# A change to a kernel

A Trainium2 kernel in raw Bass. Each change is traced through the code before it is run; then its result is given, and at the end why.

## The inputs

From the reference program:

~~~python
D_MODEL = 1024
BATCH = 1
SEQ = 256
DEPTH = 2
EXPAND = 2
MIX_W = EXPAND * D_MODEL
A_W = MIX_W // 2
B_W = MIX_W - A_W
POOL_WINDOWS = (2, 4, 8, 16)
POOL_GROUPS = len(POOL_WINDOWS)
POOL_CH = A_W // POOL_GROUPS
CONV_K = 31
IN0_W = A_W + 2 * B_W + MIX_W
HEAD_DIM = 64
N_HEADS = D_MODEL // HEAD_DIM
ATT_W = N_HEADS * HEAD_DIM
IN1_W = 4 * ATT_W
MOBA_BLOCK = 256
MOBA_TOPK = 3
Q_CHUNK = 32
N_EVEN = (DEPTH + 1) // 2
N_ODD = DEPTH // 2
EPS = 1e-6
kernel_name = "hybrid_pool_conformer_moba_block"
_drawn_inputs = setup_inputs
def setup_inputs(seed: int = 0) -> dict:
    key = jax.random.key(seed)
    ks = jax.random.split(key, 20)
    f32 = jnp.float32
    nrm = lambda k, shape, scale: jax.random.normal(k, shape, f32) * scale
    return {
        "x": nrm(ks[0], (BATCH, SEQ, D_MODEL), 1.0),
        "norm0_g": 1.0 + nrm(ks[1], (N_EVEN, D_MODEL), 0.05),
        "w_in0": nrm(ks[2], (N_EVEN, D_MODEL, IN0_W), D_MODEL ** -0.5),
        "pool_w": nrm(ks[3], (N_EVEN, POOL_GROUPS, POOL_CH, POOL_CH), POOL_CH ** -0.5),
        "pool_scale": 1.0 + nrm(ks[4], (N_EVEN, A_W), 0.1),
        "conv_w": nrm(ks[5], (N_EVEN, CONV_K, B_W), CONV_K ** -0.5),
        "conv_b": nrm(ks[6], (N_EVEN, B_W), 0.02),
        "cnorm_g": 1.0 + nrm(ks[7], (N_EVEN, B_W), 0.05),
        "cnorm_b": nrm(ks[8], (N_EVEN, B_W), 0.02),
        "w_out0": nrm(ks[9], (N_EVEN, MIX_W, D_MODEL), 0.5 * MIX_W ** -0.5),
        "norm1_g": 1.0 + nrm(ks[10], (N_ODD, D_MODEL), 0.05),
        "w_in1": nrm(ks[11], (N_ODD, D_MODEL, IN1_W), D_MODEL ** -0.5),
        "q_norm_g": 1.0 + nrm(ks[12], (N_ODD, HEAD_DIM), 0.05),
        "k_norm_g": 1.0 + nrm(ks[13], (N_ODD, HEAD_DIM), 0.05),
        "w_out1": nrm(ks[14], (N_ODD, ATT_W, D_MODEL), 0.5 * ATT_W ** -0.5),
    }
def setup_inputs(seed=0):
    import zlib
    import numpy as np
    out = dict(_drawn_inputs(seed))
    spreads = {}
    factors = {'norm0_g': 3.293,
     'pool_scale': 3.115,
     'conv_b': 8.0,
     'cnorm_g': 7.703,
     'cnorm_b': 8.0,
     'norm1_g': 6.1,
     'q_norm_g': 8.0,
     'k_norm_g': 8.0}
    for name, (base, spread) in spreads.items():
        noise = np.random.default_rng([zlib.crc32(name.encode()), seed]).standard_normal(out[name].shape)
        drawn = base * np.exp(spread * noise) if base else spread * noise
        out[name] = __import__('jax').numpy.asarray(drawn.astype(out[name].dtype))
    for name, factor in factors.items():
        out[name] = (out[name] * factor).astype(out[name].dtype)
    return out
~~~

## The kernel

This version passes the check below. Parts that the changes do not touch are left out, as marked.

~~~python
from contextlib import ExitStack
import concourse.bass as bass
from concourse import mybir
F32 = mybir.dt.float32
F32R = mybir.dt.float32r
ALU = mybir.AluOpType
ACT = mybir.ActivationFunctionType
AX_X = mybir.AxisListType.X
P = 128
S = 256
D = 1024
KD = D // P
TT = S // P
HEADS, DH = 16, 64
TAPS = 31
PAD = TAPS - 1
EPS = 1e-6
UNIT = 2048
# ... lines 19 to 22 left out
BG = [2 * i for i in range(4)]
BV = [2 * i + 1 for i in range(4)]
A = [8 + g for g in range(4)]
ZB = [12 + i for i in range(4)]
PW = 16
ZA = [17 + i for i in range(4)]
OA = [21 + i for i in range(4)]
OB = [25 + i for i in range(4)]
Z1 = [29 + i for i in range(4)]
KU = [33, 39]
QU = [35, 41]
VU = [37, 43]
# ... lines 35 to 42 stand in the diff
GQ, GK = 48, 49
CW = 50
NV = CW + KD * TAPS
IC = 0
DIST = IC + 4 * 15
IDN = DIST + 384
QSC = IDN + P
# ... lines 50 to 55 stand in the diff
        return n
    pair, second = divmod(n - PAIRS[0], 2)
# ... lines 58 to 67 stand in the diff
    return released(before[-1]) if before else None
def pairs_cut(units, i):
    return sum(1 for n in units[:i] if n not in NATIVE)
STEPS = 48
# ... lines 72 to 75 left out
    gap, to_turn, to_values, first = PAIR_TIMES[octet]
    scores = [gap * i + first + octet * VAL_STEP for i in range(4)]
    return scores, [s + to_turn for s in scores], [s + to_values for s in scores]
PAIR_TIMES = (8, 7, 11, 3), (6, 6, 10, 13)
# ... lines 80 to 96 stand in the diff
        dve += 0.75 * (n - A[0]) + 1.0
    if n in ZB or n - 1 in ZA:
        dve, act = dve + 0.8, act + 0.6
    if n in BG or n in A or n in ZB or n in ZA:
        act += 0.6
    if n in (ZB[0], PW):
# ... lines 103 to 111 stand in the diff
        dve, act = slot_work(n)
        length = 6.9 if n in NATIVE else 5.75
        dve_time = min(dve_time, 2.0) + DVE_SHARE * length - dve
        act_time = min(act_time, 2.0) + ACT_SHARE * length - act
        while dve_time > 0 or n == OA[0]:
# ... lines 117 to 125 stand in the diff
                dve_time, act_time = dve_time - 0.61, act_time - 0.8
                last.update({c: count for c in tiles})
            else:
                for c in tiles:
                    count += 1
# ... lines 131 to 145 stand in the diff
        def sb(name, shape, dt=F32):
            return ctx.enter_context(nc.sbuf_tensor(name, shape, dt))
        def sem(name):
            return ctx.enter_context(nc.semaphore(name))
        raw = sb("raw", [P, RAW, UNIT])
        w_hi = sb("w_hi", [P, CUT, UNIT], F32R)
        w_lo = sb("w_lo", [P, CUT, UNIT], F32R)
        yb_hi, yb_lo = [w[:, CUT - 1, :].rearrange("p (c t) -> p c t", c=KD) for w in (w_hi, w_lo)]
# ... lines 154 to 158 left out
        with nc.sbuf_tensor("side_ring", [P, SIDE, 2, 2, S], F32) as side_ring:
            pass
        ya_lo = sb("ya_lo", [P, KD, S], F32R)
        side_v = sb("side_v", [P, SIDE, 2, 2, S])
# ... lines 163 to 166 left out
        ones = sb("ones", [P, P])
# ... lines 168 to 180 left out
        U = part(KD * (PAD + S)).rearrange("p (c t) -> p c t", c=KD)
        V = part(KD * S).rearrange("p (c t) -> p c t", c=KD)
        SZ = part(2 * KD * S).rearrange("p (c t) -> p c t", c=2 * KD)
        YP = part(KD * S).rearrange("p (c t) -> p c t", c=KD)
        SG = part(2 * S)
        AP = part(2 * (APAD + S)).rearrange("p (c t) -> p c t", c=2)
# ... lines 187 to 190 left out
        PR = SZ[:, 0:KD, :]
        H0 = SZ[:, KD:2 * KD, :]
        SQ = YP
# ... lines 194 to 211 left out
        bank = [ctx.enter_context(nc.psum_tensor(f"bank{i}", [P, 512], F32)) for i in range(8)]
        TR, SC, PV = bank[4], (bank[5], bank[6]), bank[7]
        x_in = [sem(f"x_in{i}") for i in range(2)]
        vec_in, const_in, stored = sem("vec_in"), sem("const_in"), sem("stored")
# ... lines 216 to 221 stand in the diff
        root_ready, rinv_ready = sem("root_ready"), sem("rinv_ready")
        h_ready, hhi_ready, hlo_ready = sem("h_ready"), sem("hhi_ready"), sem("hlo_ready")
        late = sem("late")
        side_ready = [sem(f"side_ready{i}") for i in range(SIDE)]
        side_added = [[sem(f"side_added{i}{chain}") for chain in range(2)] for i in range(SIDE)]
        sig_ready, u_ready = sem("sig_ready"), sem("u_ready")
        a_ready, win, pooled, phi_ready, plo_ready = (
            sem("a_ready"), sem("win"), sem("pooled"), sem("phi_ready"), sem("plo_ready"))
# ... lines 230 to 235 stand in the diff
        sz1_ready = sem("sz1_ready")
        qk_sq, qk_ss, qk_sr, qk_si, qk_normed = (
            sem("qk_sq"), sem("qk_ss"), sem("qk_sr"), sem("qk_si"), sem("qk_normed"))
        qk_turned, qk_out, v_out = sem("qk_turned"), sem("qk_out"), sem("v_out")
        scored, neg_ready, exped, rden_ready, prob_ready = (
            sem("scored"), sem("neg_ready"), sem("exped"), sem("rden_ready"), sem("prob_ready"))
        p_turned, p_out, pv_done, oz_ready, ozhi_ready, ozlo_ready = (
            sem("p_turned"), sem("p_out"), sem("pv_done"), sem("oz_ready"), sem("ozhi_ready"), sem("ozlo_ready"))
# ... lines 244 to 249 stand in the diff
        def _(sp):
            for i in range(2):
                sp.dma_start(X[:, 4 * i:4 * i + 4, :], xT[:, 4 * i:4 * i + 4, :]).then_inc(x_in[i], 16)
            for n in range(NU):
                m = n - RAW
# ... lines 255 to 262 stand in the diff
            for m in range(4):
                sp.wait_ge(x_updated, 4 + m + 1)
                sp.dma_start(out[:, 2 * m:2 * m + 2, :], X[:, 2 * m:2 * m + 2, :]).then_inc(stored, 16)
            sp.wait_ge(stored, 64)
        @block.gpsimd
        def _(pool):
            nc.gpsimd.memset(ones[:, :], 1.0 / D).then_inc(ones_set, 1)
            nc.gpsimd.memset(eps[:, :], EPS).then_inc(ones_set, 1)
            nc.gpsimd.memset(mhalf[:, :], -0.5).then_inc(pads_set, 1)
            nc.gpsimd.memset(U[:, :, 0:PAD], 0.0).then_inc(pads_set, 1)
# ... lines 273 to 275 left out
            nc.gpsimd.tensor_tensor(qscale[:, :], C_[:, QSC:QSC + KD], column(GQ).to_broadcast([P, KD]),
                                    ALU.mult).then_inc(qs_set, 1)
            pool.wait_ge(pads_set, 3)
            for n in range(BG[1], OA[0]):
                for pair, item in side_items(n):
                    if item > 1:
                        pool.wait_ge(side_ready[pair], item + 1)
                        if item > 3:
# ... lines 284 to 289 stand in the diff
                pool.wait_ge(qk_sr, r + 1)
                nc.gpsimd.tensor_tensor(si[:, r % 2, :], sr[:, r % 2, :], mhalf[:, :], ALU.pow).then_inc(qk_si, 1)
        @block.scalar
        def _(act):
            def cut_hi(n, parts=(0, 1)):
                if n >= NU or n in NATIVE:
                    return
                act.wait_ge(raw_in[n % RAW], 16 * (n // RAW + 1))
                if slot_free(n):
# ... lines 299 to 304 stand in the diff
                act.wait_ge(rms_sum, n)
                nc.scalar.activation(root[:, :], source[:, 0:S], ACT.Sqrt, bias=eps[:, 0:1]).then_inc(root_ready, 1)
            primings = 0
            def prime(func):
# ... lines 309 to 315 left out
            def late_gate(layer, i, dst, func, done):
                act.wait_ge(late, layer + i + 1)
# ... lines 318 to 325 left out
            take_root(bank[4], 1)
            prime(ACT.Sigmoid)
            cut_hi(1, (0,))
            high_h(0, 0)
            high_h(0, 1)
            cut_hi(1, (1,))
            high_h(0, 2)
            high_h(0, 3)
            cut_hi(2)
            cut_hi(CUTS[2])
            late_gate(0, 0, SG[:, :], ACT.Sigmoid, sig_ready)
            def side_product(pair, item):
                if item > 3:
                    act.wait_ge(side_added[pair][item % 2], 16 * (item // 2 - 1))
                to = (side_ring if item > 1 else side_v)[:, pair, item % 2, :, :]
                k = side_taps(pair)[item]
                for i, c in enumerate(CONV_PAIRS[pair]):
# ... lines 343 to 352 stand in the diff
                        act.wait_ge(ya_ready, i + 1)
                        nc.scalar.copy(ya_hi[:, 2 * i:2 * i + 2, :], SZ[:, 2 * i:2 * i + 2, :]).then_inc(yahi_ready, 1)
                if n in ZB:
                    g = n - ZB[0]
                    act.wait_ge(pooled, g + 1)
                    nc.scalar.copy(yb_hi[:, 2 * g:2 * g + 2, :], YP[:, 2 * g:2 * g + 2, :]).then_inc(phi_ready, 1)
# ... lines 359 to 382 stand in the diff
                    g = n - A[0]
                    act.wait_ge(unit_done, n + 1)
                    if g == 0:
                        act.wait_ge(pads_set, 3)
                    else:
                        act.wait_ge(pooled, g)
                    nc.scalar.copy(AP[:, :, APAD:APAD + S],
                                   bank[n % 4][:, :].rearrange("p (c t) -> p c t", c=2)).then_inc(a_ready, 1)
                if n in ZB or n in ZA:
                    i = n - ZB[0] if n in ZB else n - ZA[0]
                    c = (KD if n in ZB else 0) + 2 * i
                    act.wait_ge(unit_done, n + 1)
                    nc.scalar.activation(SZ[:, c:c + 2, :], bank[n % 4][:, :].rearrange("p (c t) -> p c t", c=2),
                                         ACT.Silu).then_inc(sz_ready, 1)
                if n == PW:
                    act.wait_ge(unit_done, n + 1)
                    act.wait_ge(plo_ready, 4)
                    for e in range(KD):
                        nc.scalar.mul(YP[:, e, :], bank[4 + e // 2][:, S * (e % 2):S * (e % 2) + S],
                                      column(PS + e)).then_inc(yp_ready, 1)
            act.wait_ge(ya_ready, 4)
# ... lines 404 to 410 stand in the diff
            prime(ACT.Silu)
            for m in range(5):
                for c in (2 * m, 2 * m + 1) if m < 4 else ():
                    act.wait_ge(normed, m + 1)
                    nc.scalar.activation(V[:, c, :], V[:, c, :], ACT.Silu, bias=column(CBETA + c),
# ... lines 416 to 421 stand in the diff
            prime(ACT.Sqrt)
            for m in range(4):
                act.wait_ge(x_updated, m + 1)
                square(2, m, X)
                high_h(1, m)
            cut_hi(Z1[1])
            take_root(bank[0], 3)
            cut_hi(Z1[2])
            for m in range(4):
                high_h(2, m)
            cut_hi(Z1[3])
            def head_exp(h):
                for t, (a, b) in enumerate(((0, 128), (128, 384))):
# ... lines 435 to 437 left out
                    nc.scalar.activation(prob[:, h % 2, a:b], neg[:, h % 2, a:b], ACT.Exp, scale=-1.0,
                                         bias=nmax[:, h % 2, t:t + 1],
# ... lines 440 to 459 left out
            for i, n in enumerate(Z1):
                if i > 1:
                    cut_hi(n + 2)
# ... lines 463 to 465 left out
                else:
                    act.wait_ge(unit_done, n + 1)
                    nc.scalar.activation(to, bank[n % 4][:, :].rearrange("p (c t) -> p c t", c=2),
                                         ACT.Silu).then_inc(sz1_ready, 1)
            def qk_squares(n, octet, isq):
                for t in range(TT):
                    r = 4 * octet + 2 * isq + t
                    act.wait_ge(unit_done, n + t + 1)
                    if r >= 1:
                        act.wait_ge(qk_ss, r)
                    nc.scalar.activation(sq1[:, :], bank[(n + t) % 4][:, :], ACT.Square,
                                         scale=DH ** -0.5).then_inc(qk_sq, 1)
            def qk_turn_out(octet, isq, half):
                act.wait_ge(qk_turned, 4 * octet + 2 * isq + half + 1)
                if isq:
                    act.wait_ge(qs_set, 1)
                for c in (2 * half, 2 * half + 1):
                    a = 4 * octet + c
                    nc.scalar.mul((qT if isq else kT)[:, octet, c, :], TR[:, (c % 2) * S:(c % 2) * S + S],
                                  qscale[:, a:a + 1] if isq else column(GK)).then_inc(qk_out, 1)
            def value_out(octet):
                n = VU[octet]
                for t in range(TT):
                    act.wait_ge(unit_done, n + t + 1)
                    nc.scalar.copy(vv[:, octet, t, :], bank[(n + t) % 4][:, :]).then_inc(v_out, 1)
            for octet in range(2):
                for u, n in enumerate((KU[octet], QU[octet], VU[octet])):
                    for i in range(16):
                        s = 16 * u + i
                        for half in range(2):
                            if s == KT_AT[half]:
                                qk_turn_out(octet, 0, half)
                            if s == QT_AT[half]:
                                qk_turn_out(octet, 1, half)
                        attention_step(s + STEPS * (octet - 1))
                        if i in CUT_HI_AT:
                            cut_hi(n + 2 + CUT_HI_AT.index(i))
# ... lines 503 to 506 left out
            for s in range(STEPS, STEPS + 40):
                attention_step(s)
                if s == STEPS + 2:
                    cut_hi(O1[2])
                if s == STEPS + 6:
                    cut_hi(O1[3])
# ... lines 513 to 519 stand in the diff
                    dve.wait_ge(hi_cut, 2 * s + half + 1)
                    nc.vector.tensor_tensor(halves(w_lo, cut_slot(n), half), halves(raw, n % RAW, half),
                                            halves(w_hi, cut_slot(n), half).bitcast(F32), ALU.subtract).then_inc(lo_cut, 1)
            def gained(layer, m):
                for c in (2 * m, 2 * m + 1):
                    last = nc.vector.tensor_scalar((H0, H)[layer][:, c, :], X[:, c, :], column((G0, G1)[layer] + c), None, ALU.mult)
# ... lines 526 to 531 left out
            folds = 0
            def fold(group, pairs):
                nonlocal folds
                steps = ((0, 4, 4), (0, 2, 2), (0, 1, 1)) if pairs == 4 else ((0, 2, 2), (0, 4, 2))
                for i, (a, b, n) in enumerate(steps):
                    if pairs == 4 and i == 0:
                        dve.wait_ge(sq_ready, 4 * group + 4)
                    elif pairs == 3:
                        dve.wait_ge(sq_ready, 4 * group + i + 2)
                    if i:
                        dve.wait_ge(folded, folds)
                    nc.vector.tensor_tensor(SQ[:, a:a + n, :], SQ[:, a:a + n, :], SQ[:, b:b + n, :],
                                            ALU.add).then_inc(folded, 1)
                    folds += 1
# ... lines 546 to 558 left out
            def scale_late(layer, i, dst):
                n = EARLY[layer][i]
                dve.wait_ge(unit_done, n + 1)
                nc.vector.tensor_tensor(dst, bank[n % 4][:, :].rearrange("p (c t) -> p c t", c=2),
                                        rinv[:, :].unsqueeze(1).to_broadcast([P, 2, S]), ALU.mult).then_inc(late, 1)
# ... lines 564 to 580 left out
            cut_lo(2)
            scale_late(0, 0, SG2)
            def window_sums(g):
                width = WINDOWS[g]
                dve.wait_ge(a_ready, g + 1)
                src = AP
                count = sum(lv + 2 for lv in range(g))
                for lv in range(g + 1):
# ... lines 589 to 591 left out
                    if lv:
                        dve.wait_ge(win, count + lv)
                    nc.vector.tensor_tensor(dst[:, :, lo:APAD + S], src[:, :, lo:APAD + S],
                                            src[:, :, lo - shift:APAD + S - shift], ALU.add).then_inc(win, 1)
                    src = dst
                dve.wait_ge(win, count + g + 1)
                F = width - 1
                inv = C_[:, IC + 15 * g:IC + 15 * g + F].unsqueeze(1).to_broadcast([P, 2, F])
                nc.vector.scalar_tensor_tensor(YP[:, 2 * g:2 * g + 2, F:S], src[:, :, APAD + F:APAD + S], 1.0 / width,
# ... lines 601 to 603 left out
                nc.vector.tensor_tensor(FX[:, :, 0:F], src[:, :, APAD:APAD + F], inv, ALU.mult).then_inc(win, 1)
                dve.wait_ge(win, count + g + 2)
                nc.vector.tensor_tensor(YP[:, 2 * g:2 * g + 2, 0:F], FX[:, :, 0:F], AP[:, :, APAD:APAD + F],
                                        ALU.subtract).then_inc(pooled, 1)
            def taps(n):
                for tiles, k, product, ready, _ in CONV_PLAN.get(n, ()):
                    c = tiles[0]
                    if ready:
                        dve.wait_ge(tap, ready)
                    else:
                        dve.wait_ge(first_tap, tiles[-1] + 1)
                    if k is None:
                        pair, chain = divmod(product, 2)
                        dve.wait_ge(side_added[pair][chain], 16 * ((SIDE_ITEMS - chain + 1) // 2 - 1))
                        nc.vector.tensor_tensor(V[:, c:c + 2, :], V[:, c:c + 2, :], side_v[:, pair, chain, :, :],
                                                ALU.add).then_inc(tap, 1)
                    elif product is None:
                        nc.vector.scalar_tensor_tensor(V[:, c, :], U[:, c, k:k + S], column(CW + TAPS * c + k),
# ... lines 622 to 632 stand in the diff
                    nc.vector.tensor_tensor(V[:, 2 * m:2 * m + 2, :], V[:, 2 * m:2 * m + 2, :],
# ... lines 634 to 641 stand in the diff
                    dve.wait_ge(sig_ready, i + 1)
# ... lines 643 to 648 stand in the diff
                    g = n - ZB[0]
                    dve.wait_ge(phi_ready, g + 1)
                    nc.vector.tensor_tensor(yb_lo[:, 2 * g:2 * g + 2, :], YP[:, 2 * g:2 * g + 2, :],
                                            yb_hi[:, 2 * g:2 * g + 2, :].bitcast(F32), ALU.subtract).then_inc(plo_ready, 1)
                if m in ZA:
                    i = m - ZA[0]
                    dve.wait_ge(sz_ready, 4 + i + 1)
                    dve.wait_ge(yp_ready, 2 * i + 2)
                    nc.vector.tensor_tensor(SZ[:, 2 * i:2 * i + 2, :], SZ[:, 2 * i:2 * i + 2, :],
# ... lines 658 to 671 stand in the diff
                nc.vector.tensor_tensor(V[:, 2 * m:2 * m + 2, :], V[:, 2 * m:2 * m + 2, :],
                                        rinv[:, :].unsqueeze(1).to_broadcast([P, 2, S]), ALU.mult).then_inc(normed, 1)
            def gate_yb(m):
                dve.wait_ge(swished, 2 * m + 2)
                nc.vector.tensor_tensor(SZ[:, KD + 2 * m:KD + 2 * m + 2, :], SZ[:, KD + 2 * m:KD + 2 * m + 2, :],
                                        V[:, 2 * m:2 * m + 2, :], ALU.mult).then_inc(yb_ready, 1)
            def low_yb(m):
                if OB[m] in NATIVE:
# ... lines 680 to 683 left out
            dve.wait_ge(sz_ready, 8)
            normalise(0)
            normalise(1)
            cut_lo(OB[0], (0,))
# ... lines 688 to 690 left out
            cut_lo(OB[0], (1,))
# ... lines 692 to 697 left out
            for n in range(OB[1], Z1[1]):
                cut_lo(n)
            def residual(m, layer):
                if m < 3:
                    dve.wait_ge(bank_closed, 3 * layer + m + 1)
                else:
                    dve.wait_ge(unit_done, (Z1[0], NU)[layer])
                nc.vector.tensor_tensor(X[:, 2 * m:2 * m + 2, :], X[:, 2 * m:2 * m + 2, :],
                                        bank[(4, 0)[layer] + m][:, :].rearrange("p (c t) -> p c t", c=2),
                                        ALU.add).then_inc(x_updated, 1)
# ... lines 708 to 767 left out
            def qk_sums(r):
                dve.wait_ge(qk_sq, r + 1)
                nc.vector.tensor_reduce(ss[:, r % 2, :], sq1[:, :].rearrange("p (h d) -> p h d", d=DH),
                                        AX_X, ALU.add).then_inc(qk_ss, 1)
            def qk_norm(n, r):
                t = r % 2
                src = bank[(n + t) % 4][:, :].rearrange("p (h d) -> p h d", d=DH)
# ... lines 775 to 777 left out
                nc.vector.tensor_tensor(qn[:, t, :].rearrange("p (h d) -> p h d", d=DH), src,
                                        si[:, t, :].unsqueeze(2).to_broadcast([P, 8, DH]),
                                        ALU.mult).then_inc(qk_normed, 1)
            for octet in range(2):
                for u, n in enumerate((KU[octet], QU[octet], VU[octet])):
                    for i in range(16):
                        attention_step(16 * u + i + STEPS * (octet - 1))
                        for half in range(2):
                            if u and i == SUM_AT[half]:
                                qk_sums(4 * octet + 2 * (u - 1) + half)
                            if u and i == NORM_AT[half]:
                                qk_norm(n - 2, 4 * octet + 2 * (u - 1) + half)
                            if i == CUT_LO_AT[half]:
                                cut_lo(n + 2 + half)
            for s in range(STEPS, STEPS + 40):
                attention_step(s)
                if s == STEPS + 2:
                    cut_lo(O1[2])
                if s == STEPS + 6:
                    cut_lo(O1[3])
# ... lines 798 to 800 left out
        def _(pe):
            def product(dst, stationary, moving, start, stop):
                (wh, wl), (ah, al) = stationary, moving
                nc.tensor.matmul(dst, wh, ah, start=start, stop=False, skip_group_check=True)
                nc.tensor.matmul(dst, wh, al, start=False, stop=False, skip_group_check=True)
                return nc.tensor.matmul(dst, wl, ah, start=False, stop=stop, skip_group_check=True)
            def arrived(n, half):
# ... lines 808 to 815 stand in the diff
            def channel_step(n, k, h_wait=None):
                if k % 4 == 0:
                    arrived(n, k // 4)
                if n == 0:
                    if k % 2 == 0:
                        pe.wait_ge(h_ready, k // 2 + 1)
                elif h_wait is not None and k % 2 == 0:
                    pe.wait_ge(hlo_ready, 4 * h_wait + k // 2 + 1)
                hi, lo = (ya_hi, ya_lo) if n in EARLY[0] + EARLY[1] else (h_hi, h_lo)
                for c in range(2):
                    a = k * UC + c * P
                    wr, wp = piece(n, a, a + P)
                    dst = bank[n % 4][:, c * S:c * S + S]
                    start, stop = k == 0 and c == 0, k == KD - 1
                    if n in NATIVE:
                        last = nc.tensor.matmul(dst, wr, (H if n else H0)[:, k, :], start=start, stop=stop, skip_group_check=True)
                    else:
                        last = product(dst, wp, (hi[:, k, :], lo[:, k, :]), start, stop)
                if k == KD - 1:
                    last.then_inc(unit_done, 1)
            def token_step(n, k, t):
# ... lines 837 to 839 left out
                s = cut_slot(n)
                wh, wl = [w[:, s:s + 2, k * UC:(k + 1) * UC] for w in (w_hi, w_lo)]
                ah, al = h_hi[:, k, t * P:t * P + P], h_lo[:, k, t * P:t * P + P]
                last = product(bank[(n + t) % 4][:, :].rearrange("p (b c) -> p b c", b=2), (ah, al), (wh, wl),
                               k == 0, k == KD - 1)
                if k == KD - 1:
                    last.then_inc(unit_done, 1)
            def out_product(n, kt, m, y, tile, acc, start, stop):
                a = kt * D + m * P
                wr, wp = piece(n, a, a + P)
                y_hi, y_lo = y
                dst = bank[acc + m // 2][:, S * (m % 2):S * (m % 2) + S]
                if n in NATIVE:
                    return nc.tensor.matmul(dst, wr, SZ[:, (KD if n in OB else 0) + tile, :],
                                            start=start and m % 2 == 0, stop=stop, skip_group_check=True)
                return product(dst, wp,
                               (y_hi[:, tile, :], y_lo[:, tile, :]), start and m % 2 == 0, stop)
            pe.wait_ge(ones_set, 1)
            for _ in range(WARM):
                nc.tensor.matmul(bank[7][:, 0:P], ones[:, :], ones[:, :], start=True, stop=True, skip_group_check=True)
            def square_sums(folds, tiles, dst, last):
                if folds:
                    pe.wait_ge(folded, folds)
                for c in tiles:
                    if not folds and c % 2 == 0:
                        pe.wait_ge(sq_ready, 8 + c // 2 + 1 if dst is bank[0] else c // 2 + 1)
                    summed = nc.tensor.matmul(dst[:, 0:S], ones[:, :], SQ[:, c, :], start=(c == 0),
                                              stop=(last and c == tiles[-1]), skip_group_check=True)
                if last:
                    summed.then_inc(rms_sum, 1)
            square_sums(0, range(KD), bank[4], True)
            for n in range(PW):
                if n >= 4:
                    m = n - 4
                    if m in BG and m not in EARLY[0]:
                        pe.wait_ge(sig_ready, m // 2 + 1)
                    elif m in BG:
                        pe.wait_ge(late, 1)
                    elif m in BV:
                        pe.wait_ge(u_ready, m // 2 + 1)
                    elif m in A:
                        pe.wait_ge(a_ready, m - A[0] + 1)
                for k in range(KD):
                    channel_step(n, k, 0 if n == 1 else None)
            n = PW
            for g in range(4):
# ... lines 886 to 890 left out
                for ct in range(2):
                    for e in range(2):
                        a = (2 * g + ct) * UC + e * P
                        wr, wp = piece(n, a, a + P)
                        last = product(bank[4 + g][:, e * S:e * S + S], wp,
                                       (yb_hi[:, 2 * g + ct, :], yb_lo[:, 2 * g + ct, :]), ct == 0 and e == 0, ct == 1)
            last.then_inc(unit_done, 1)
            for n in ZA:
                if n != ZA[3]:
                    pe.wait_ge(sz_ready, n - ZA[0] + 2)
# ... lines 901 to 911 stand in the diff
                    pe.wait_ge(ya_ready, i + 1)
                else:
                    pe.wait_ge(yalo_ready, pairs_cut(OA, i + 1))
                for kt in range(2):
# ... lines 916 to 927 stand in the diff
                    pe.wait_ge(yb_ready, i + 1)
                else:
                    pe.wait_ge(yblo_ready, pairs_cut(OB, i + 1))
                for kt in range(2):
                    arrived(n, kt)
                    for m in range(KD):
                        last = out_product(n, kt, m, (yb_hi, yb_lo), 2 * i + kt, 4, False, False)
                last.then_inc(unit_done, 1)
            def closing(units, y, first_tile, acc, ready):
                pe.wait_ge(ready[0], ready[1])
                for n in units:
                    assert n not in NATIVE
                    arrived(n, 1)
                for m in range(KD):
                    for u, n in enumerate(units):
                        for kt in range(2):
                            last = out_product(n, kt, m, y, first_tile + 2 * u + kt, acc, False, u == len(units) - 1 and kt == 1)
                        if m == KD - 1 and u == 0 and len(units) == 2:
                            last.then_inc(unit_done, 1)
                    if m % 2 == 1 and m < KD - 1:
                        last.then_inc(bank_closed, 1)
                last.then_inc(unit_done, 1)
            closing(OB[2:], (yb_hi, yb_lo), 4, 4, (yblo_ready, pairs_cut(OB, 4)))
            for n in Z1:
                if n % 4 == 0:
                    pe.wait_ge(root_ready, 3)
                for k in range(KD):
                    channel_step(n, k, {Z1[0]: 1, Z1[2]: 2}.get(n))
                    if n == Z1[0] and k == 1:
                        square_sums(5, (0, 1), bank[0], False)
                    if n == Z1[0] and k == 2:
                        square_sums(0, (6, 7), bank[0], True)
            def turn_qk(octet, isq, half):
# ... lines 961 to 963 left out
                for c in range(2):
                    for t in range(TT):
                        a = (2 * half + c) * P
                        last = nc.tensor.transpose(TR[:, c * S + t * P:c * S + t * P + P], qn[:, t, a:a + P], ident)
                last.then_inc(qk_turned, 1)
                turned.append(("qk", 2 * (r + half + 1)))
            turned = []
            def turn_bank_free():
                if turned:
                    kind, count = turned[-1]
                    pe.wait_ge(qk_out if kind == "qk" else p_out, count)
            def pair_scores(pair):
# ... lines 976 to 979 left out
                for t, keys in enumerate((P, S)):
                    for odd in range(2):
                        r = DH * odd
                        done = nc.tensor.matmul(SC[odd][:, P * t:P * t + keys], qT[r:r + DH, j, c, P * t:P * t + P],
                                                kT[r:r + DH, j, c, 0:keys], start=t == 0, stop=True,
                                                skip_group_check=True)
# ... lines 986 to 994 left out
            def pair_values(pair):
# ... lines 996 to 1000 left out
                for t, queries in enumerate((S, P)):
                    for odd in range(2):
                        a, r = DH * (2 * (pair % 4) + odd), DH * odd
                        done = nc.tensor.matmul(PV[r:r + DH, S - queries:S], vv[:, j, t, a:a + DH],
                                                pT[:, odd, S * t:S * t + queries], start=t == 0, stop=t == 1,
                                                skip_group_check=True)
# ... lines 1007 to 1019 left out
            def pair_banks_free(n, t):
                m = n - 4
                if m in Z1:
                    pe.wait_ge(sz1_ready, m + t - Z1[0] + 1)
                elif m in VU:
                    pe.wait_ge(v_out, 2 * VU.index(m) + t + 1)
# ... lines 1026 to 1043 left out
            for i in range(3):
                n = O1[i]
                for kt in range(2):
                    pe.wait_ge(ozlo_ready, 2 * i + kt + 1)
# ... lines 1048 to 1055 left out
                last.then_inc(unit_done, 1)
# ... lines 1057 to 1065 left out
            for m in range(KD):
                last = out_product(O1[3], 1, m, (ya_hi, ya_lo), 7, 0, False, True)
                if m % 2 == 1:
                    last.then_inc(bank_closed if m < KD - 1 else unit_done, 1)
def kernel(x, norm0_g, w_in0, pool_w, pool_scale, conv_w, conv_b, cnorm_g, cnorm_b, w_out0,
# ... lines 1071 to 1101 left out
    scale = -DH ** -0.5 * 2.0 ** (8.0 * (heads + 1) / HEADS)
# ... lines 1103 to 1115 left out
~~~

## The check

Each version is built for the chip and then run in the instruction-level simulator with its race detector on. The run must end, and the outputs must be finite and agree with the reference within bounds. A version can fail by a data race, a semaphore race, a deadlock, NaN or inf, wrong values, a read of memory that it has not written, or a refusal by the build. The simulator fills memory that was never written with NaN and refuses most reads of bytes that still belong to an earlier tile.

## Change 1, to the kernel above

~~~diff
--- before.py
+++ after.py
@@ -35,8 +35,10 @@
 PAIRS = [33 + 2 * i for i in range(6)]
 O1 = [45 + i for i in range(4)]
 NU = 49
-NATIVE = frozenset((0, 5, 7, 9, 11, 14, 17, 21, 22, 25))
-WARM = 15
+NATIVE = frozenset((0, 5, 8, 11, 13, 15, 17, 21, 25))
+ADDED = (22, 24)
+SPARE = 22
+WARM = 12
 RAW = 4
 CUT = 4
 G0, PS, CB, CG, CBETA, G1 = (8 * i for i in range(6))
@@ -50,6 +52,8 @@
 NC = QSC + KD
 def cut_index(n):
     return sum(1 for m in range(n) if m not in NATIVE)
+def low_cuts(n):
+    return sum(1 for m in range(n) if m not in NATIVE and m not in ADDED)
 CUTS = [n for n in range(NU) if n not in NATIVE]
 def stored_at(n):
     if not PAIRS[0] <= n < O1[0]:
@@ -58,10 +62,14 @@
     octet, kind = divmod(pair, 3)
     return PAIRS[0] + 3 * (2 * octet + second) + kind
 def cut_slot(n):
-    return (cut_index(n) - cut_index(Z1[0])) % 3 if n < Z1[0] else (n - Z1[0]) % 4
+    if n == SPARE or n >= Z1[0]:
+        return (n - Z1[0]) % 4 if n >= Z1[0] else CUT - 1
+    return (cut_index(n) - (n > SPARE) - cut_index(Z1[0]) + 1) % 3
 def released(n):
     return n + 1 if n < PAIRS[0] or n >= O1[0] else PAIRS[(n - PAIRS[0]) // 2] + 2
 def slot_free(n):
+    if n == SPARE:
+        return released(PW)
     if n == Z1[3]:
         return released(OB[3])
     before = [m for m in CUTS if m < n and cut_slot(m) == cut_slot(n)]
@@ -80,17 +88,25 @@
 VAL_STEP = 32
 CONV_PAIRS = tuple((2 * i, 2 * i + 1) for i in range(4))
 SIDE = 2
-SIDE_ITEMS = 12
+SIDE_ITEMS = 15
 PRODUCTS = 4
+LATE_RING = 2
 LAST_PRODUCT = ZA[0] - 1
 def side_taps(pair):
     return range(TAPS - SIDE_ITEMS, TAPS) if pair < SIDE else ()
 def side_items(n):
     return [(pair, n - BG[pair + 1]) for pair in range(SIDE) if 0 <= n - BG[pair + 1] < SIDE_ITEMS]
+def product_free(product):
+    if product >= LATE_FROM:
+        i = product - LATE_FROM
+        return FOLDED[i] if i < LATE_RING else PRODUCT_USED[product - LATE_RING]
+    return PRODUCT_USED[product - PRODUCTS] if product >= PRODUCTS else 0
 def slot_work(n):
     dve, act = 0, 0.8 * len(side_items(n))
-    if n + 2 not in NATIVE and n < OA[0]:
+    if n + 2 not in NATIVE and n + 2 not in ADDED and n < OA[0]:
         dve, act = dve + 2.3, act + 1.9
+    if n + 4 == SPARE:
+        act += 4.0
     if n - 1 in BV:
         dve, act = dve + 0.6, act + 1.0
     if n - 1 in A:
@@ -103,9 +119,9 @@
         act += 1.3 if n == ZB[0] else 3.2
     return dve, act
 def conv_plan():
-    plan, last, used, count, before = {}, {}, [], 0, None
+    plan, last, used, count, before, late, folded, homes = {}, {}, [], 0, None, None, [], []
     left = {pair: [k for k in range(1, TAPS) if k not in side_taps(pair)] for pair in range(4)}
-    folds = list(range(2 * SIDE))
+    folds = [2 * pair + (SIDE_ITEMS + i) % 2 for pair in range(SIDE) for i in range(2)]
     dve_time = act_time = 0.0
     for n in range(BG[1], OA[0] + 1):
         plan[n] = []
@@ -117,9 +133,15 @@
             here = [pair for pair in left if left[pair] and CONV_PAIRS[pair][0] // 2 < n // 2]
             if not here:
                 break
-            pair = max(here, key=lambda p: (len(left[p]) - (2 if p == before else 0), -p))
+            pair = max(here, key=lambda p: (len(left[p]) - (2 if p == before else 0) - (0 if here == [p] or p < n // 2 - 1 else NEW_LAST), -p))
             before, k, tiles = pair, left[pair].pop(0), CONV_PAIRS[pair]
-            if act_time > 0.8 and pair < (n - 1) // 2 and n <= LAST_PRODUCT:
+            if n == LAST_PRODUCT + 1 and late is None:
+                late = len(used)
+            if late is not None:
+                free = len(folded) >= LATE_RING or len(used) - late < len(folded)
+            else:
+                free = pair < (n - 1) // 2
+            if act_time > 0.8 and free and n < OA[0]:
                 count += 1
                 plan[n].append((tiles, k, len(used), max(last.get(c, 0) for c in tiles), count))
                 used.append(count)
@@ -131,15 +153,19 @@
                     plan[n].append(((c,), k, None, last.get(c, 0), count))
                     last[c] = count
                 dve_time -= 0.8
-        while folds and n >= BG[folds[0] // 2 + 1] + SIDE_ITEMS + 1 + folds[0] % 2:
+        while folds and n >= BG[folds[0] // 2 + 1] + SIDE_ITEMS + (len(folds) + 1) % 2:
             tiles = CONV_PAIRS[folds[0] // 2]
             count += 1
             plan[n].append((tiles, None, folds.pop(0), max(last[c] for c in tiles), count))
+            folded.append(count)
+            homes.append(plan[n][-1][2])
             dve_time -= 0.61
             last.update({c: count for c in tiles})
-    return plan, last, used
-DVE_SHARE, ACT_SHARE = 0.97, 0.9
-CONV_PLAN, TILE_DONE, PRODUCT_USED = conv_plan()
+    return plan, last, used, late, folded, homes
+DVE_SHARE, ACT_SHARE, NEW_LAST = 0.95, 0.95, 40
+CONV_PLAN, TILE_DONE, PRODUCT_USED, LATE_FROM, FOLDED, HOMES = conv_plan()
+MEAN_AT = 1, 1, 1
+SUM2_AT = 2, 1, 5
 EARLY = (BG[0],), (Z1[0], Z1[1])
 def hybrid_trunk(nc, xT, w, vec, const, out):
     with ExitStack() as ctx:
@@ -216,6 +242,8 @@
         raw_in = [sem(f"raw_in{i}") for i in range(RAW)]
         ones_set, pads_set, qs_set = sem("ones_set"), sem("pads_set"), sem("qs_set")
         hi_cut, lo_cut = sem("hi_cut"), sem("lo_cut")
+        minus_hi = sem("minus_hi")
+        lo_added = [sem(f"lo_added{i}") for i in range(2)]
         unit_done = sem("unit_done")
         sq_ready, folded = sem("sq_ready"), sem("folded")
         rms_sum = sem("rms_sum")
@@ -230,6 +258,7 @@
         sz_ready, yp_ready = sem("sz_ready"), sem("yp_ready")
         ya_ready, yahi_ready, yalo_ready = sem("ya_ready"), sem("yahi_ready"), sem("yalo_ready")
         first_tap, product_ready, tap = sem("first_tap"), sem("product_ready"), sem("tap")
+        mean_folded = sem("mean_folded")
         mean_sum, centred, normed, swished = sem("mean_sum"), sem("centred"), sem("normed"), sem("swished")
         yb_ready, ybhi_ready, yblo_ready = sem("yb_ready"), sem("ybhi_ready"), sem("yblo_ready")
         bank_closed, x_updated = sem("bank_closed"), sem("x_updated")
@@ -244,6 +273,12 @@
         block = ctx.enter_context(nc.Block())
         def column(c, n=1):
             return V_[:, c:c + n]
+        def product_home(product):
+            if product < LATE_FROM:
+                b = 2 * (product % PRODUCTS)
+                return PR[:, b:b + 2, :]
+            pair, chain = divmod(HOMES[(product - LATE_FROM) % LATE_RING], 2)
+            return side_v[:, pair, chain, :, :]
         def halves(t, slot, half):
             return t[:, slot, half * (UNIT // 2):(half + 1) * (UNIT // 2)]
         @block.sync
@@ -255,8 +290,11 @@
                 if m >= 0:
                     if m in NATIVE:
                         sp.wait_ge(unit_done, m + 1)
+                    elif m in ADDED:
+                        for half in range(2):
+                            sp.wait_ge(lo_added[half], 16 * ADDED.index(m) + 16)
                     else:
-                        sp.wait_ge(lo_cut, 2 * cut_index(m) + 2)
+                        sp.wait_ge(lo_cut, 2 * low_cuts(m) + 2)
                 sp.dma_start(raw[:, n % RAW, :], w[stored_at(n), :, :]).then_inc(raw_in[n % RAW], 16)
                 if n == 3:
                     sp.dma_start(C_[:, :], const).then_inc(const_in, 16)
@@ -284,6 +322,11 @@
                             pool.wait_ge(side_added[pair][item % 2], 16 * (item // 2 - 1))
                         pool.dma_start(side_v[:, pair, item % 2, :, :], side_ring[:, pair, item % 2, :, :],
                                        accum_op=ALU.add).then_inc(side_added[pair][item % 2], 16)
+            for i, n in enumerate(ADDED):
+                for half in range(2):
+                    pool.wait_ge(minus_hi, 2 * i + half + 1)
+                    pool.dma_start(halves(w_lo, cut_slot(n), half).bitcast(F32), halves(raw, n % RAW, half),
+                                   accum_op=ALU.add).then_inc(lo_added[half], 16)
             for r in range(8):
                 pool.wait_ge(qk_ss, r + 1)
                 nc.gpsimd.tensor_scalar(sr[:, r % 2, :], ss[:, r % 2, :], EPS, None, ALU.add).then_inc(qk_sr, 1)
@@ -299,6 +342,10 @@
                     act.wait_ge(unit_done, slot_free(n))
                 for half in parts:
                     nc.scalar.copy(halves(w_hi, cut_slot(n), half), halves(raw, n % RAW, half)).then_inc(hi_cut, 1)
+                    if n in ADDED:
+                        act.wait_ge(hi_cut, 2 * cut_index(n) + half + 1)
+                        nc.scalar.mul(halves(w_lo, cut_slot(n), half), halves(w_hi, cut_slot(n), half).bitcast(F32),
+                                      -1.0).then_inc(minus_hi, 1)
             def square(group, m, source):
                 nc.scalar.activation(SQ[:, 2 * m:2 * m + 2, :], source[:, 2 * m:2 * m + 2, :], ACT.Square).then_inc(sq_ready, 1)
             def take_root(source, n):
@@ -343,10 +390,14 @@
                     last = nc.scalar.mul(to[:, i, :], U[:, c, k:k + S], column(CW + TAPS * c + k))
                 last.then_inc(side_ready[pair], 1)
             for n in range(1, OA[0] + 1):
-                if n + 2 != CUTS[2]:
+                if n + 2 != CUTS[2] and n + 2 not in ADDED:
                     cut_hi(n + 2)
+                if n + 4 == SPARE:
+                    cut_hi(SPARE)
+                if n == OA[0]:
+                    cut_hi(OA[3])
                 if n == ZA[0]:
-                    act.wait_ge(tap, PRODUCT_USED[-1])
+                    act.wait_ge(tap, PRODUCT_USED[LATE_FROM - 1])
                 if n - 1 in ZA:
                     i = n - 1 - ZA[0]
                     if OA[i] not in NATIVE:
@@ -359,24 +410,24 @@
                 for tiles, k, product, _, _ in CONV_PLAN.get(n, ()):
                     if product is None or k is None:
                         continue
-                    if product >= PRODUCTS:
-                        act.wait_ge(tap, PRODUCT_USED[product - PRODUCTS])
+                    if product_free(product):
+                        act.wait_ge(tap, product_free(product))
                     for i, c in enumerate(tiles):
-                        last = nc.scalar.mul(PR[:, 2 * (product % PRODUCTS) + i, :], U[:, c, k:k + S],
+                        last = nc.scalar.mul(product_home(product)[:, i, :], U[:, c, k:k + S],
                                              column(CW + TAPS * c + k))
                     last.then_inc(product_ready, 1)
+                if n in BG[1:] or n == A[0]:
+                    for c in (n - 2, n - 1):
+                        if c == n - 2:
+                            act.wait_ge(u_ready, n // 2)
+                        nc.scalar.activation(V[:, c, :], U[:, c, 0:S], ACT.Identity, bias=column(CB + c),
+                                             scale=column(CW + TAPS * c)).then_inc(first_tap, 1)
                 if n in BG:
                     i = n // 2
                     act.wait_ge(unit_done, n + 1)
                     if i >= 1:
                         act.wait_ge(u_ready, i)
                     nc.scalar.activation(SG[:, :], bank[n % 4][:, :], ACT.Sigmoid).then_inc(sig_ready, 1)
-                if n in BG[1:] or n == A[0]:
-                    for c in (n - 2, n - 1):
-                        if c == n - 2:
-                            act.wait_ge(u_ready, n // 2)
-                        nc.scalar.activation(V[:, c, :], U[:, c, 0:S], ACT.Identity, bias=column(CB + c),
-                                             scale=column(CW + TAPS * c)).then_inc(first_tap, 1)
                 for pair, item in side_items(n):
                     side_product(pair, item)
                 if n in A:
@@ -404,7 +455,6 @@
             for m in range(4):
                 act.wait_ge(centred, m + 1)
                 square(1, m, V)
-            cut_hi(OA[0] + 3)
             prime(ACT.Sqrt)
             cut_hi(OB[0])
             take_root(bank[2], 2)
@@ -416,6 +466,7 @@
                                          scale=column(CG + c)).then_inc(swished, 1)
                 if m >= 1 and OB[m - 1] not in NATIVE:
                     act.wait_ge(yb_ready, m)
+                    act.wait_ge(unit_done, released(SPARE))
                     nc.scalar.copy(yb_hi[:, 2 * m - 2:2 * m, :], SZ[:, KD + 2 * m - 2:KD + 2 * m, :]).then_inc(ybhi_ready, 1)
             for n in range(OB[1], Z1[1]):
                 cut_hi(n)
@@ -513,7 +564,7 @@
         @block.vector
         def _(dve):
             def cut_lo(n, parts=(0, 1)):
-                if n >= NU or n in NATIVE:
+                if n >= NU or n in NATIVE or n in ADDED:
                     return
                 s = cut_index(n)
                 for half in parts:
@@ -622,11 +673,19 @@
                                                        V[:, c, :], ALU.mult, ALU.add).then_inc(tap, 1)
                     else:
                         dve.wait_ge(product_ready, product + 1)
-                        b = 2 * (product % PRODUCTS)
-                        nc.vector.tensor_tensor(V[:, c:c + 2, :], V[:, c:c + 2, :], PR[:, b:b + 2, :],
+                        nc.vector.tensor_tensor(V[:, c:c + 2, :], V[:, c:c + 2, :], product_home(product),
                                                 ALU.add).then_inc(tap, 1)
             assert BG[0] in NATIVE
             dve.wait_ge(pads_set, 3)
+            def fold_mean():
+                for c in range(KD):
+                    dve.wait_ge(tap, TILE_DONE[c])
+                for i, n in enumerate((4, 2, 1)):
+                    if i:
+                        dve.wait_ge(mean_folded, i)
+                    src = SQ if i else V
+                    nc.vector.tensor_tensor(SQ[:, 0:n, :], src[:, 0:n, :], src[:, n:2 * n, :],
+                                            ALU.add).then_inc(mean_folded, 1)
             def centre():
                 dve.wait_ge(mean_sum, 1)
                 for m in range(4):
@@ -634,8 +693,6 @@
                                             bank[1][:, 0:S].unsqueeze(1).to_broadcast([P, 2, S]),
                                             ALU.subtract).then_inc(centred, 1)
             for n in range(1, OA[0] + 1):
-                if n < OA[0]:
-                    cut_lo(n + 2)
                 m = n - 1
                 if m in BV:
                     i = m // 2
@@ -643,6 +700,8 @@
                     dve.wait_ge(unit_done, m + 1)
                     value = bank[m % 4][:, :].rearrange("p (c t) -> p c t", c=2)
                     nc.vector.tensor_tensor(U[:, 2 * i:2 * i + 2, PAD:PAD + S], value, SG2, ALU.mult).then_inc(u_ready, 1)
+                if n < OA[0]:
+                    cut_lo(n + 2)
                 if m in A:
                     window_sums(m - A[0])
                 if n in ZB:
@@ -658,14 +717,15 @@
                                             YP[:, 2 * i:2 * i + 2, :], ALU.mult).then_inc(ya_ready, 1)
                 taps(n)
                 if n == OA[0]:
+                    fold_mean()
+                    cut_lo(OA[2], (0,))
                     centre()
-                    cut_lo(n + 2)
+                    cut_lo(OA[2], (1,))
                 if m in ZA and OA[i] not in NATIVE:
                     dve.wait_ge(yahi_ready, pairs_cut(OA, i + 1))
                     nc.vector.tensor_tensor(ya_lo[:, 2 * i:2 * i + 2, :], SZ[:, 2 * i:2 * i + 2, :],
                                             ya_hi[:, 2 * i:2 * i + 2, :].bitcast(F32), ALU.subtract).then_inc(yalo_ready, 1)
             fold(1, 4)
-            cut_lo(OA[0] + 3)
             take_inverse(2)
             dve.wait_ge(sq_ready, 8)
             def normalise(m):
@@ -808,8 +868,10 @@
                 if n in NATIVE:
                     if half == 0:
                         pe.wait_ge(raw_in[n % RAW], 16 * (n // RAW + 1))
+                elif n in ADDED:
+                    pe.wait_ge(lo_added[half], 16 * ADDED.index(n) + 16)
                 else:
-                    pe.wait_ge(lo_cut, 2 * cut_index(n) + half + 1)
+                    pe.wait_ge(lo_cut, 2 * low_cuts(n) + half + 1)
             def piece(n, a, b):
                 s = cut_slot(n)
                 return raw[:, n % RAW, a:b], (w_hi[:, s, a:b], w_lo[:, s, a:b])
@@ -901,11 +963,10 @@
                 for k in range(KD):
                     channel_step(n, k)
             def channel_mean():
-                for c in range(KD):
-                    pe.wait_ge(tap, TILE_DONE[c])
-                    last = nc.tensor.matmul(bank[1][:, 0:S], ones[:, :], V[:, c, :], start=(c == 0), stop=(c == KD - 1),
-                                            skip_group_check=True)
-                last.then_inc(mean_sum, 1)
+                pe.wait_ge(sz_ready, 6)
+                pe.wait_ge(mean_folded, 3)
+                nc.tensor.matmul(bank[1][:, 0:S], ones[:, :], SQ[:, 0, :], start=True, stop=True,
+                                 skip_group_check=True).then_inc(mean_sum, 1)
             pe.wait_ge(yp_ready, KD)
             for i, n in enumerate(OA):
                 if n in NATIVE:
@@ -916,12 +977,11 @@
                     arrived(n, kt)
                     for m in range(KD):
                         last = out_product(n, kt, m, (ya_hi, ya_lo), 2 * i + kt, 4, i == 0 and kt == 0, False)
-                    if i == 2 and kt == 0:
-                        square_sums(3, (0,), bank[2], True)
+                        if (i, kt, m) == MEAN_AT:
+                            channel_mean()
+                        if (i, kt, m) == SUM2_AT:
+                            square_sums(3, (0,), bank[2], True)
                 last.then_inc(unit_done, 1)
-                if i == 0:
-                    pe.wait_ge(sz_ready, 6)
-                    channel_mean()
             for i in range(2):
                 n = OB[i]
                 if n in NATIVE:
~~~

### Trace

1. Hunks in order.
- `NATIVE` changes. `ADDED = (22, 24)` and `SPARE = 22` are new, and `WARM` is 12.
- `low_cuts`, `cut_slot` and `slot_free` alter the w_hi/w_lo slot map.
- `SIDE_ITEMS` is 15, `LATE_RING` is 2, and `product_free` is new.
- `conv_plan` gains late products and reorders folds; `MEAN_AT` and `SUM2_AT` are new.
- New semaphores: `minus_hi`, `lo_added[2]`, `mean_folded`. New helper: `product_home`.
- SP raw-slot waits change. Pool gains accumulating DMAs into w_lo.
- ACT gains the `-1.0` multiply, cuts 22 and 24 earlier, moves the first taps, and adds a wait before the later `yb_hi` copy.
- DVE skips ADDED, gains `fold_mean`, and moves `cut_lo`.
- PE changes `arrived` and the places of the mean and square-sum matmuls.

2. Slots. The cut units below 29 are 1,2,3,4,6,7,9,10,12,14,16,18,19,20,22,23,24,26,27,28, so `cut_index(29)` is 20. Unit 1 has index 0 and slot (0-20+1)%3 = 2; unit 2 has slot 0; unit 20 (index 13) slot 0; unit 22 slot 3; unit 23 (15-1-20+1 = -5) slot 1; unit 24 slot 2; unit 28 slot 2. Unit 24 follows unit 19 in slot 2, so ACT waits unit_done 20. The rotation is sound.

3. Slot 3 is also `yb_hi`/`yb_lo`. Does unit 22 overwrite pooled data that PW still reads? `slot_free(22)` returns `released(PW)` = 17, the count reached when PW's last matmul ends. The later `yb_hi` copy waits `released(SPARE)` = 23, and DVE writes `yb_lo` for OB after `ybhi_ready`. Both directions are covered.

4. Order on `hi_cut`. ACT at n=18 issues cut 20, then 22. At n=20 unit 22 is skipped; at n=21 it issues 23, then 24. That is index order, so DVE's `2 * s + half + 1` still names the right copy. On `lo_cut`, DVE issues 20, 23, 26, matching `low_cuts`. Token units call lines 837-839, which are left out, so their wait cannot be checked.

5. Could ACT at n=18 stall for ever on raw 22? SP loads 21 before 22, and 21 waits `unit_done` 18, since 17 is native. PE unit 17 needs sz_ready 2, given at ACT n=13. Load 22 needs cut 18, which DVE makes at n=16. Nothing later in ACT is needed, so the stall ends.

6. Side taps. Pair 0 uses n=2..16, pair 1 n=4..18. Chain 0 has items 2,4,...,14, seven DMAs, and the fold waits 16*((15+1)//2-1) = 112. Chain 1 has six and waits 96. The folds are [1,0,3,2]: 1 needs n>=18, 0 needs 17, 3 needs 20, 2 needs 19, hence two at n=18 and two at n=20. Counts agree.

7. `side_ring` is released before `ya_lo` is allocated, and both are 8 KiB, so they can share bytes. With 22 now cut, `ya_lo[2:4]` is written at n=19 and could cover pair 0 chain 1. DVE waited for both pair 0 chains in taps(18). For n=20, tiles 4 and 5 could cover pair 1 chain 0, and taps(20) precedes the `ya_lo` write. That possible overlap is ordered. Where `ya_hi` lives is left out.

8. Late products use `HOMES[0]` and `HOMES[1]`, both in side_v pair 0. ACT waits `FOLDED[i]`, then `PRODUCT_USED[product - 2]`. DVE's fold itself followed the DMA's full count, so the ACT write is after both accumulate and read. PR is cleared for ZA by `PRODUCT_USED[LATE_FROM - 1]`. The first late products come at n=19, after the folds at n=18, so ACT and DVE do not wait on each other.

9. `fold_mean` writes SQ, which is YP. DVE's last YP read is its own `ya_ready` multiply just before. Trips n=4,2,1 wait mean_folded 1 and 2, and `TILE_DONE` guards V. PE reads `SQ[:, 0, :]` after count 3; ACT's squares overwrite SQ after `centred`, hence after `mean_sum`. Bank 1's earlier reader is the ZA[0] Silu, sz_ready 5, covered by the wait for 6. Bank 2 needs 6. `ones` holds 1/D, so one matmul over the folded tile gives the mean.

10. Position of the mean. PE reaches (1,1,1) in unit 22 and waits DVE's fold, which needs no PE result past unit 20. At (2,1,5) PE waits `folded` 3; cut 23 half 1 precedes that fold on DVE, and centre needs only the mean already issued. No cycle appears.

11. The low piece by DMA. ACT writes hi, waits hi_cut, writes -hi to w_lo, and increments `minus_hi`. Pool waits `2 * i + half + 1` and accumulates raw into w_lo, viewed as F32 so nothing is cast, on the GpSimd queue, where the Trainium skill's DMA page places accumulation. Operands are disjoint by half and unit, so no accumulate overlaps another. The Trainium skill does not say whether an F32R operand may be filled through an F32 view.

12. Who can satisfy `lo_added`? For half 0 Pool issues unit 22 on minus_hi 1 and unit 24 on minus_hi 3; both do `.then_inc(lo_added[half], 16)`. PE at unit 22 waits 16*0+16 = 16, and SP waits 16 before loading raw slot 2 again. Unit 24 waits 32.

13. Is the DMA for 22 complete before the DMA for 24 is issued? Pool has only `pool.wait_ge(minus_hi, 2 * i + half + 1)` between them. ACT gives minus_hi 3 at n=21 after hi copies of 23 and 24, whose gates are raw_in, unit_done 19 and 20, and ACT's own earlier wait for unit_done 21. SP's load of 24 waits on unit 20's lo_cut. None passes through `lo_added`, and PE consumes 22 only after unit 21. So both DMAs can be in flight on one semaphore.

14. The Trainium skill's DMA page says each of 16 engines posts its own +1, that completion is not ordered between DMAs, and that a wait can pass on a mixture of increments from two DMAs sharing a semaphore. Here 16 could be reached by some engines of 22 and some of 24; PE would then read `-hi` unfinished, and SP could overwrite raw 22 during the accumulate. The side chains instead wait `side_added` before each next DMA with item above 3, and `raw_in` has one semaphore per slot. The split of `lo_added` by half does not separate the two units.

15. Remaining places. The moved first taps' wait `u_ready, n // 2` equals the sigmoid's. Native units other than 0 read H, so the new native 8, 13 and 15 do not meet the ZB writes into H0.

16. Weighing. Slots, folds and the mean close. The open fault is the `lo_added` wait for 16, which increments of the unit 24 DMA can also meet because no wait separates the two. In time they are probably some units apart, so a detector that judges only the actual run might let it by, and the data would then be right. The forecast is a semaphore race.

Verdict before the run: it fails with a semaphore race (chance of passing: 40 in 100).

### Result

The version failed with a semaphore race.

~~~text
SemaphoreRace: Pool (I-250) increments semaphore 115:lo_added0 from 16 to 32 and is not ordered after PE (I-2853)'s wait for it >= 16, which can be met by Pool (I-246) (incremented it to 16) and also by this update: on hardware the wait may pass after either.
~~~

## Trying a fix

Steps 13 and 14 found it: I-246 and I-250 are the Pool DMAs of units 22 and 24, half 0, both on `lo_added0`, and I-2853 is PE's wait for 16. Pool must wait for the first count before issuing the second DMA, on both halves.

~~~diff
--- before.py
+++ after.py
@@ -326,4 +326,6 @@
                 for half in range(2):
                     pool.wait_ge(minus_hi, 2 * i + half + 1)
+                    if i:
+                        pool.wait_ge(lo_added[half], 16 * i)
                     pool.dma_start(halves(w_lo, cut_slot(n), half).bitcast(F32), halves(raw, n % RAW, half),
                                    accum_op=ALU.add).then_inc(lo_added[half], 16)
~~~

Each increment of unit 24's DMA is now ordered after the sixteen of unit 22, which closes the race for PE's wait and for SP's wait alike. Counts stay 16 and 32, and no semaphore or space is added. The new wait needs only a DMA already issued, so it adds no cycle. What remains is a second fault hidden by the first, in left-out lines or in the shared slots; the slots traced sound, so a pass is likely. Chance of passing: 85 in 100.

The patched version passed the check.

The run confirms that a Pool wait for `lo_added[half]` between the two units satisfies the check; nothing ran on a chip. It is a cure, since unit 24's increments now come after all of unit 22's, for SP's waits too. It gives up the overlap of the two units' accumulates in one half. The run does not prove the F32 view of `w_lo`, nor any other hunk, alone.

## Why change 1 failed

The message applies this rule: a DMA's increment that a `>=` wait did not count must be ordered after that wait, or after the increments that it counted. The Trainium skill's DMA page gives the chip's side, the separate +1 of each engine. The harm on a chip would be real; the code does not tell how often it would show.

Before the change, DVE made every low piece and its own `lo_cut` increments counted them, so the `lo_cut` waits counted no DMA's increments. In the passing kernel `side_added` is reused too, but Pool waits for the chain's earlier counts first.

The trace in hindsight. The forecast was right. Step 13 decided it, and step 14 tied it to the engines' separate increments. Step 1 is false in "cuts 22 and 24 earlier" for unit 22: the old `NATIVE` held 22, so it had no cut before; only unit 24 moved earlier. Step 1 is also false in listing `low_cuts` among what alters the slot map: it only counts the cuts behind the `lo_cut` waits. Step 15 is false in "Native units other than 0 read H" for units 21 and 25, which read `SZ` through `out_product`; for the channel units 8, 13 and 15 its conclusion holds. The recounted slots, the 112 and 96 of the folds, `unit_done` 19 and 20, and `minus_hi` 1 and 3 all hold. Step 3's "DVE writes `yb_lo` for OB after `ybhi_ready`" rests on left-out lines, as does the token-unit wait in step 4, which said so. The message settles step 16's doubt: the detector does not let the pair by merely because of its timing. The patched version's pass leaves step 11's F32 view unobjected in the check only, which is the build and the simulator.

To carry over. When several DMAs share one semaphore and some wait counts only the earlier ones, check that each later DMA is ordered after that wait, or after the full count that it waits for. A wait on the data's producer does not do this unless the producer is itself so ordered. A wait that counts all of the DMAs needs no such order among them.
